# A change to a kernel

A Trainium2 kernel in raw Bass. Each change is traced through the code before it is run; then its result is given, and at the end why.

## The inputs

From the reference program:

~~~python
D_MODEL = 1024
BATCH = 1
SEQ = 256
DEPTH = 2
DEC_BATCH = 8
DEC_SEQ = 4
PAST_LEN = 256
PAGE_SIZE = 128
HEAD_DIM = 64
N_HEADS_A = D_MODEL // HEAD_DIM
MOBA_BLOCK = 256
MOBA_TOPK = 3
MOBA_QCHUNK = 128
DIL_GROUPS = ((128, 1), (512, 4), (2048, 16))
N_GROUPS_B = len(DIL_GROUPS)
N_HEADS_B = D_MODEL // (2 * HEAD_DIM)
W_MAX = max(w for w, _ in DIL_GROUPS)
ROT_DIM = HEAD_DIM // 4
ROPE_THETA = 500000.0
ATTN_SCALE = HEAD_DIM ** -0.5
D_FF = 2816
N_EXPERTS = 8
TOP_K = 2
D_FF_EXPERT = 3584
MOE_BLOCK = 128
N_A_LAYERS = DEPTH // 2
N_B_LAYERS = DEPTH - N_A_LAYERS
N_DENSE = (DEPTH + 1) // 2
N_MOE = DEPTH // 2
RMS_EPS = 1e-6
kernel_name = 'yoco_moba_dilated_moe_step'
~~~

The reference program's inputs, by name, type and shape:

~~~text
x_prompt: float32 [1, 256, 1024]
x_sample: float32 [8, 4, 1024]
cache_a_k: float32 [1, 20, 128, 16, 64]
cache_a_v: float32 [1, 20, 128, 16, 64]
cache_b_k: float32 [8, 256, 8, 64]
cache_b_v: float32 [8, 256, 8, 64]
page_table: int32 [8, 2]
norm_attn_a: float32 [1, 1024]
w_qkv_a: float32 [1, 1024, 3072]
qnorm_a: float32 [1, 64]
knorm_a: float32 [1, 64]
w_o_a: float32 [1, 1024, 1024]
norm_kv_b: float32 [1024]
w_kv_b: float32 [1024, 1024]
knorm_b: float32 [64]
norm_attn_b: float32 [1, 1024]
w_q_b: float32 [1, 1024, 1536]
qnorm_b: float32 [1, 64]
w_o_b: float32 [1, 512, 1024]
norm_ffn: float32 [2, 1024]
w_gu_dense: float32 [1, 1024, 5632]
w_down_dense: float32 [1, 2816, 1024]
w_router: float32 [1, 1024, 8]
w_gu_moe: float32 [1, 8, 1024, 7168]
w_down_moe: float32 [1, 8, 3584, 1024]
~~~

## The kernel

This version passes the check below. Parts that the changes do not touch are left out, as marked.

~~~python
import concourse.bass as bass
from concourse import mybir
from contextlib import ExitStack
F32 = mybir.dt.float32
F32R = mybir.dt.float32r
I32 = mybir.dt.int32
ALU = mybir.AluOpType
ACT = mybir.ActivationFunctionType
AXX = mybir.AxisListType.X
AXXY = mybir.AxisListType.XY
P = 128
D = 1024
KD = D // P
SEQ = 256
NSEQ, QLEN = 8, 4
NSAMP = NSEQ * QLEN
# ... lines 17 to 20 left out
DH = 64
# ... lines 22 to 24 left out
NE = 8
# ... lines 26 to 30 left out
TB = [(0, P), (P, P), (2 * P, NSAMP)]
# ... lines 32 to 37 left out
CAP, NG = 96, 3
HALF_W = (512, 384)
# ... lines 40 to 48 left out
for _name, _n in (("ident", P), ("headsum", 32), ("headspread", P), ("featsum", P), ("cos", T), ("sin", T), ("before", P),
                  ("ones", P), ("slots", P), ("expert", NE * 3), ("over", 2 * NE * 2), ("row0", 3 * NE), ("extra", NE), ("fold", NE),
# ... lines 51 to 69 left out
def build_program(nc, io):
    ctx = ExitStack()
    with ctx:
# ... lines 73 to 75 left out
        def sem(name):
            if name not in named:
                named[name] = ctx.enter_context(nc.semaphore(name))
            return named[name]
# ... lines 80 to 85 left out
        xT = sb("xT", [P, KD, T])
# ... lines 87 to 94 left out
        def con(name, rows=P):
            a, b = CONST[name]
            return cst[0:rows, a:b]
# ... lines 98 to 112 left out
        def attention(tag, nh, ng, nmask, off):
# ... lines 114 to 123 left out
            b["vraw"] = [in_raw(o, 1024, 2) if r else at(f"vraw{i}_{tag}", o, [P, 2, 512])[:, :, :] for i, (r, o) in enumerate(off["vraw"])]
            b["keys"] = [(in_raw(o, 4 * T, 1)[:, 0] if r else at(f"keys{i}_{tag}", o, [P, 4 * T])[:, :]).rearrange("p (b c n) -> p b c n", b=9, c=4)
                         for i, (r, o) in enumerate(off["keys"])]
# ... lines 127 to 163 left out
        def score_unit(b, k, g):
            t = next(i for i, js in enumerate(b["of"]) if k in js)
            first, n = b["of"][t][0], len(b["of"][t])
            return b["ng"] * first + n * g + k - first
# ... lines 168 to 177 left out
        def masked_place(b, unit):
            return next(i + 1 for i, (k, g) in enumerate(masked_order(b)) if score_unit(b, k, g) == unit)
        def masked_count(b, k):
            return max(i + 1 for i, (kk, _) in enumerate(masked_order(b)) if kk == k)
# ... lines 182 to 201 left out
        xtok = at("xtok", 0, [P, 3, D])
        act = at("act", 36864, [P, NG, 32 * KE])
        pm4 = at("pm4", 47616, [P, 3, NG, P])
        pmt4 = at("pmt4", 52224, [P, NG, T])
        sg = at("sg", 58368, [P, NG, 512])
        xg = at("xg", 64512, [P, NG, 32 * KD])
        out_rows = at("out_rows", 70656, [P, NG, 256])
        htok = at("htok", 12288, [P, 3, D])
        mixed = [at("mixed0", 12288, [P, 3, D]), at("mixed1", 24576, [P, 3, D])]
        zeros = at("zeros", 92928, [P, NG, 256])
        am = at("am", 78848, [P, NG, 512])
        pm = at("pm", 86016, [P, 3, P])
        xgs = at("xgs", 89088, [P, D])
        out_toks = at("out_toks", 73728, [P, D])
        rw = sb("rw", [P, KD, NE])
# ... lines 217 to 224 stand in the diff
        rowf = at("rowf", 93184, [P, 4, 3])
        rowi = at("rowi", 93312, [P, 4, 3], I32)
        mst = at("mst", 95264, [P, 3, 8])
        ovf = at("ovf", 95360, [P, 12, 2 * NE])
        tabf = at("tabf", 96128, [P, 16])
        tab = at("tab", 96192, [P, 16], I32)
        h_rows = nc.dram_tensor("h_rows", (NBLK + 1, CAP, D), F32, kind="Internal").ap()
        o_rows = nc.dram_tensor("o_rows", (NBLK + 1, CAP, D), F32, kind="Internal").ap()
        h_flat, o_flat = (x.rearrange("b s d -> (b s) d") for x in (h_rows, o_rows))
# ... lines 234 to 241 left out
        psum = ctx.enter_context(nc.psum_tensor("psum", [P, 8, 512], F32))
        ps = [psum[:, i, :] for i in range(8)]
# ... lines 244 to 267 left out
        def split_hi(eng, p, size):
# ... lines 269 to 271 left out
            nc.scalar.activation(whi[:, p % SPL, 0:size], raw[:, p % RAW, 0:size], ACT.Copy).then_inc(hi_ready, 1)
# ... lines 273 to 322 left out
        def key_load(eng, b, n, pages=None):
# ... lines 324 to 329 left out
            elif b["keys_after"][slot] is not None:
                eng.wait_ge(pieces_split, last_piece(b, b["keys_after"][slot]) + 1)
            if b is A:
# ... lines 333 to 360 left out
        def _(eng):
            eng.dma_start(cst[:, G0:NCONST], io["const"][:, G0:NCONST]).then_inc(sem("gains_loaded"), 16)
            eng.dma_start(xT[:, 0:KD // 2, :], io["xT"][:, 0:KD // 2, :]).then_inc(sem("x_loaded"), 16)
            eng.dma_start(xT[:, KD // 2:KD, :], io["xT"][:, KD // 2:KD, :]).then_inc(sem("x_rest"), 16)
# ... lines 365 to 414 left out
            def expert_loads(n, e, e_next, h_next, last=False):
                for q in range(RING, PER if last else PER + RING):
                    eng.wait_ge(pieces_used, PER * n + PRE + q - RING + 1)
                    expert_load(n, q, e if q < PER else e_next)
                    if q == RING + 2:
                        eng.wait_ge(sem("out_copied"), n + 1)
                        eng.dma_start(block_rows(o_rows, n), out_toks[0:CAP, :])\
                            .then_inc(sem("last_stored" if last else "out_stored"), 16)
                    if q == 20 and not last:
                        eng.wait_ge(sem("rows_moved"), 96)
                        eng.wait_ge(sem("xg_ready"), n + 1)
# ... lines 426 to 430 left out
            eng.wait_ge(sem("route_ready"), 3)
            over = entry(slice(T_N, T_N + 1), OVER)
            expert_loads(NE - 2, NE - 2, entry(slice(T_E, T_E + 1), NE - 1), entry(slice(T_H, T_H + 1), NBLK - 1))
            with eng.If(over == 0):
                expert_loads(NE - 1, NE - 1, None, None, last=True)
            with eng.Else():
# ... lines 437 to 441 left out
                expert_loads(OVER + NE - 1, NE - 1, None, None, last=True)
            for i in range(6):
                c, half = i // 2, i % 2
                t0, w = TB[c]
# ... lines 446 to 450 left out
        def _(eng):
            eng.dma_start(pgt[0:1, :], io["page_table"]).then_inc(sem("pages_loaded"), 16)
            eng.wait_ge(sem("x_loaded"), 16)
            for k in range(POOL_SQ):
                if k == KD // 2:
                    eng.wait_ge(sem("x_rest"), 16)
                nc.gpsimd.tensor_tensor(sq[:, k], xT[:, k], xT[:, k], ALU.mult).then_inc(sem("x_squared"), 1)
            eng.wait_ge(sem("pages_loaded"), 16)
            def cosine(b, r):
                eng.wait_ge(sem(f"gained_{b['tag']}"), r + 1)
                nc.gpsimd.tensor_tensor(b["dest"][r], b["gained"][r % 4], con("cos"), ALU.mult).then_inc(sem(f"waved_{b['tag']}"), 1)
            def sine(b, r):
                eng.wait_ge(sem(f"shuffled_{b['tag']}"), r + 1)
                nc.gpsimd.tensor_tensor(sq[:, 5 + r % 3], sq[:, 5 + r % 3], con("sin"), ALU.mult).then_inc(sem(f"waved_{b['tag']}"), 1)
# ... lines 465 to 512 left out
            def norm_add(tag, before):
                for k in range(1, KD):
                    if k == 1:
                        eng.wait_ge(sem("norm_squared"), norm_count(tag, 0) - POOL_SQ)
                    else:
                        eng.wait_ge(sem("norm_added"), before + k - 1)
# ... lines 519 to 586 left out
            eng.wait_ge(sem("rows_ready"), 6)
            eng.wait_ge(sem("route_ready"), 2)
            for c in range(3):
                w = TB[c][1]
                for i in range(2):
                    nc.gpsimd.indirect_dma_start(h_flat, bass.IndirectOffsetOnAxis(ap=rowi[0:w, i, c:c + 1], axis=0),
                                                 htok[0:w, c, :], None).then_inc(sem("rows_moved"), 16)
# ... lines 594 to 602 left out
        def _(eng):
# ... lines 604 to 617 left out
            def norm_total(tag, added):
                eng.wait_ge(sem("norm_added"), added)
                nc.tensor.matmul(ps[NORM_BANK[tag]][:, 0:T], con("featsum"), sq[:, 0], start=True, stop=True).then_inc(sem("norm_summed"), 1)
# ... lines 621 to 682 left out
            def turn_values(b, v):
# ... lines 684 to 689 left out
                for t0, n in TB:
                    ins = nc.tensor.transpose(ps[V_BANKS[v % 2]][0:n, t0:t0 + P], b["vT"][:, v, t0:t0 + n], con("ident"))
                ins.then_inc(sem(f"vtok_turned_{tg}"), 1)
            def attend(b):
# ... lines 694 to 696 left out
                def bank_free(k, g):
# ... lines 698 to 704 left out
                    elif ng == 1:
# ... lines 706 to 732 left out
                def turn_probs(k, kind):
# ... lines 734 to 750 left out
                    for c in range(2):
                        nc.tensor.transpose(bank[:, c * P:(c + 1) * P], p[:, c * P:(c + 1) * P], con("ident"))
                    w = P if kind == P_ else NSAMP
                    nc.tensor.transpose(bank[0:w, 2 * P:3 * P], p[:, 2 * P:2 * P + w], con("ident")).then_inc(sem(f"pt_turned_{tg}"), 1)
                def pair_values(ks, j):
# ... lines 756 to 762 left out
                    for c, t0, n in ((0, 0, 2 * P), (1, P, P)):
                        for i in range(2):
                            h = 2 * j + i
                            ins = nc.tensor.matmul(pv_out(b, j)[64 * i:64 * i + 64, t0:t0 + n], b["vtok"][:, c, h * DH:(h + 1) * DH],
# ... lines 767 to 769 left out
                def sample_values(k, z):
# ... lines 771 to 778 left out
                    for s in range(4):
                        n = 4 * z + s
                        slot = n % b["vring"]
                        for half in range(2):
                            for c in range(4):
                                at_ = 2 * P * s + P * half + 32 * c
                                ins = nc.tensor.matmul(out_bank[32 * c:32 * c + 32, 0:P], b["sblk"][:, at_:at_ + 32],
                                                       b["vraw"][slot][:, half, c * P:(c + 1) * P], start=False, stop=s == 3 and half == 1)
                        ins.then_inc(sem(f"spv_done_{tg}"), 1)
                pick = con("ident").rearrange("p (j s h q) -> p h s j q", j=4, s=4, h=2)
# ... lines 789 to 798 left out
                for t in range(n + lag + 2):
# ... lines 800 to 802 left out
                    elif kind == S_:
# ... lines 804 to 814 left out
                    elif kind2 == S_:
# ... lines 816 to 821 left out
            def router(part):
# ... lines 823 to 825 left out
                for c in range(4):
                    ins = nc.tensor.matmul(ps[6][32 * c:32 * c + 32, 0:T], rwg[:, 4 * part + c], xT[:, 4 * part + c], start=part == 0, stop=part == 1)
                if part == 1:
                    ins.then_inc(sem("routed"), 1)
            def residual(p0, tiles, tag, b, early=False):
                kn, xh, xl, tg = b["nj"], b["ohi"], b["olo"], b["tag"]
                per, groups = tiles[1], kn // 4
                first = 4 * (groups - 1)
                for m in range(2) if early else range(KD):
# ... lines 835 to 841 left out
                    for k in range(first) if early else range(first if m < 2 else 0, kn):
# ... lines 843 to 882 left out
            for m in range(KD):
                for part in range(2):
# ... lines 885 to 889 left out
                    elif part == 0:
# ... lines 891 to 900 left out
            residual(P_WOB, tiles_wob, "wob", B)
            def turn_rows(src, bank, i):
                half, c = i % 2, i // 2
                t0, w = TB[c]
                for u in range(4):
                    ins = nc.tensor.transpose(ps[bank][0:w, u * P:(u + 1) * P], src[:, 4 * half + u, t0:t0 + w], con("ident"))
                return ins
            def turn_gained(i):
# ... lines 909 to 922 stand in the diff
            ins.then_inc(sem("logits_turned"), 1)
            eng.wait_ge(sem("norm_added"), ROW_ADD + KD - 1)
# ... lines 925 to 944 stand in the diff
                for c, (t0, w) in enumerate(TB):
                    if c == 2:
                        eng.wait_ge(sem("y_added"), 2)
                    for r in range(NG):
                        for j in range(4):
                            row = slice(32 * j, 32 * j + 32)
                            ins = nc.tensor.matmul(ps[j + 4 * (c % 2)][0:w, 0:256], pmt4[row, r, t0:t0 + w],
                                                   out_rows[row, r, :], start=r == 0, stop=r == NG - 1)
                    ins.then_inc(sem("scattered"), 1)
            def one_hot_turn(r):
                if r == 0:
                    eng.wait_ge(sem("one_hot"), 2)
                if r == 2:
                    eng.wait_ge(sem("pmt_copied"), 1)
                for c, (t0, w) in enumerate(TB):
                    ins = nc.tensor.transpose(ps[(6, 7, 6)[r]][:, t0:t0 + w], pm4[0:w, c, r, :], con("ident", w)[:, 0:w])
                ins.then_inc(sem("one_hot_turned"), 1)
            def gather():
                eng.wait_ge(sem("one_hot"), 1)
                for c, (t0, w) in enumerate(TB):
# ... lines 965 to 994 stand in the diff
                        eng.wait_ge(sem("gated_up"), 6 * n + NG)
                    gate_or_up(n, q)
                    if last and q == 8:
                        eng.wait_ge(sem("out_copied"), n + 1)
                        one_hot_turn(0)
                        one_hot_turn(1)
                    if last and q == 11:
                        one_hot_turn(2)
                kk = 0
                for dq in range(EXP_DN):
                    q = EXP_GU + dq
                    take_expert(n, q)
                    if dq == 0:
                        eng.wait_ge(sem("act_ready"), 6 * n + NG)
                        eng.wait_ge(sem("out_copied"), n + 1)
                        if last:
                            eng.wait_ge(sem("pmt_copied"), NG)
                    for k in range(DN_CHUNKS[dq]):
                        if kk == 16:
                            eng.wait_ge(sem("act_ready"), 6 * n + 2 * NG)
                        for r in range(NG):
                            for j in range(4):
                                ins = nc.tensor.matmul(ps[6 + r // 2][32 * j:32 * j + 32, 256 * (r % 2):256 * (r % 2) + 256], act[:, r, 32 * kk:32 * kk + 32],
                                                       wexp[:, q % RING, k * D + 256 * j:k * D + 256 * j + 256],
                                                       start=kk == 0 and r != 1, stop=kk == KE - 1, skip_group_check=r < 2)
# ... lines 1020 to 1029 stand in the diff
            eng.wait_ge(sem("route_ready"), 3)
            over = eng.value_load(tab[0:1, T_N:T_N + 1], min_val=0, max_val=OVER)
            with eng.If(over == 0):
                expert(NE - 1, last=True)
                scatter()
            with eng.Else():
                with eng.Fori(0, OVER) as t:
                    expert(t + NE - 1)
                    expert_begin(t + NE)
                expert(OVER + NE - 1, last=True)
                scatter()
        @block.scalar
        def _(eng):
# ... lines 1043 to 1049 left out
            eps = con("eps")
            def square(k):
                nc.scalar.activation(sq[:, k], xT[:, k], ACT.Square).then_inc(sem("norm_squared"), 1)
# ... lines 1053 to 1055 left out
            def norm_hi(name, k, dst):
                nc.scalar.activation(dst[:, k], xT[:, k], ACT.Copy, scale=gain(name, k)).then_inc(sem("norm_hi_ready"), 1)
            def project(b, tiles, gains):
                nrot, nt, tg = b["nrot"], b["nrot"] + b["nv"], b["tag"]
                for m in range(nt):
                    if m % 2 == 0:
                        split_upto(b["pieces"] + m // 2 + 2)
                    if m < nrot:
# ... lines 1064 to 1070 left out
                        nc.scalar.activation(b["gained"][m % 4], ps[m % 4][:, 0:T], ACT.Copy, scale=gains(m))\
# ... lines 1072 to 1078 left out
            def copy_values(b, v):
# ... lines 1080 to 1084 left out
                nc.scalar.activation(b["vtok"][:, 0:2, v * P:(v + 1) * P], bank[:, 0:2 * P].rearrange("p (c n) -> p c n", c=2), ACT.Copy)
                nc.scalar.activation(b["vtok"][0:NSAMP, 2, v * P:(v + 1) * P], bank[0:NSAMP, 2 * P:3 * P], ACT.Copy)\
                    .then_inc(sem(f"vtok_done_{tg}"), 1)
            def attend(b):
                tg, nj, ng = b["tag"], b["nj"], b["ng"]
                def copy_probs(k, kind, u):
                    eng.wait_ge(sem(f"pt_turned_{tg}"), k + 1)
                    if kind == P_:
                        if u >= 4:
                            eng.wait_ge(sem(f"pv_done_{tg}"), u - 3)
                        nc.scalar.activation(b["pt"][:, u % 4, :], pt_bank(b, k)[:, 0:384], ACT.Copy).then_inc(sem(f"pt_copied_{tg}"), 1)
                        return
                    if u == 0:
                        eng.wait_ge(sem("sblk_cleared"), 1 if b is A else 2)
# ... lines 1099 to 1101 left out
                    nc.scalar.activation(b["spn"][0:NSAMP, :], pt_bank(b, k)[0:NSAMP, 2 * P:3 * P], ACT.Copy)
                    nc.scalar.activation(blk, pt_bank(b, k)[:, 0:2 * P].rearrange("p (k s x) -> p s k x", s=4, x=8), ACT.Copy)\
                        .then_inc(sem(f"pt_copied_{tg}"), 1)
                def exp(k, kind, u):
                    if k >= b["ps"] and ng == 1:
                        eng.wait_ge(sem(f"pt_turned_{tg}"), k - b["ps"] + 1)
# ... lines 1108 to 1110 left out
                    if kind == P_:
                        eng.wait_ge(sem(f"maxed_{tg}"), u + 1)
                        st = b["st"][:, u % 4]
                        for i, (lo, hi) in enumerate(((0, P), (P, 384))):
# ... lines 1115 to 1120 left out
                def normalise(k, u):
# ... lines 1122 to 1124 left out
                    nc.scalar.activation(p[:, 0:P], p[:, 0:P], ACT.Copy, scale=st[:, 16:17])
                    nc.scalar.activation(p[:, P:384], p[:, P:384], ACT.Copy, scale=st[:, 17:18]).then_inc(sem(f"probs_{tg}"), 1)
                def scale_out(z):
                    eng.wait_ge(sem(f"spv_done_{tg}"), 4 * (z + 1))
                    nc.scalar.activation(b["pvs"][:, :], ps[b["s_bank"]][:, 0:P], ACT.Copy, scale=b["sst"][:, z % 2, 8:9])                        .then_inc(sem("so_scaled"), 1)
                def sample_high(z):
                    eng.wait_ge(sem("picked"), b["z0"] + z + 1)
                    t0, j0 = SEQ + 16 * (z // (nj // 4)), 4 * z % nj
                    nc.scalar.activation(b["ohi"][:, j0:j0 + 4, t0:t0 + 16].rearrange("p j (s q) -> p j s q", q=QLEN),
                                         ps[b["s_bank"]][:, 0:64].rearrange("p (s j q) -> p j s q", s=4, j=4), ACT.Copy).then_inc(sem("so_high"), 1)
                def output_high(j):
                    eng.wait_ge(sem(f"pv_done_{tg}"), 2 * j + 2)
                    nc.scalar.activation(b["ohi"][:, j, 0:SEQ], pv_out(b, j), ACT.Copy).then_inc(sem(f"o_copied_{tg}"), 1)
# ... lines 1138 to 1141 left out
                def output(t):
# ... lines 1143 to 1145 left out
                    elif kind == S_:
# ... lines 1147 to 1151 left out
                for t in range(len(b["units"]) + 5):
                    now = jobs_of(b, t)
                    kind4, i4 = unit_at(b, t - 4)
                    if ng == 1:
                        if kind4 == S_:
                            sample_high(i4)
                        before = jobs_of(b, t - 1)
                        for k in before[0:1]:
# ... lines 1160 to 1166 left out
                        for k in before[1:2]:
                            copy_job(k)
                        output(t - 2)
                    else:
                        prompts = [k if k not in b["late"] else None for k in jobs_of(b, t - 1) if b["jobs"][k][0] == P_]
                        before = jobs_of(b, t - 2)
                        for k in prompts[0:1]:
                            if k is not None:
                                normalise(k, b["jobs"][k][1])
                        for k in before[0:1]:
# ... lines 1177 to 1182 left out
                        for k in before[1:2]:
                            copy_job(k)
                        for k in prompts[1:2]:
                            if k is not None:
# ... lines 1187 to 1202 left out
            for m in range(KD):
                if m % 2 == 0:
                    split_upto(P_WO + m // 2 + 2)
                elif m == 5:
# ... lines 1207 to 1212 left out
            for i in range(GU_P // 2 + 1):
# ... lines 1214 to 1220 left out
                if i >= 1:
                    for s in range(2):
                        t = 2 * (i - 1) + s
                        eng.wait_ge(sem("gated"), t + 1)
                        nc.scalar.activation(gh[:, t], gate_u[:, t % 4], ACT.Copy).then_inc(sem("act_hi"), 1)
# ... lines 1226 to 1237 left out
            for k in range(KD):
                eng.wait_ge(sem("added"), added("wob", k + 1))
                nc.scalar.activation(sq[:, k], xT[:, k], ACT.Square).then_inc(sem("norm_squared"), 1)
# ... lines 1241 to 1243 left out
            nc.scalar.activation(lg, ps[6][:, 0:T], ACT.Copy).then_inc(sem("logits_copied"), 1)
            eng.wait_ge(sem("mst_ready"), 1)
            eng.wait_ge(sem("rows_summed"), 1)
            nc.scalar.activation(mst[:, 0:2, 1], ps[5][:, 0:2], ACT.Sqrt, bias=eps, scale=1.0 / D)
            nc.scalar.activation(mst[0:NSAMP, 2, 1:2], ps[5][0:NSAMP, 2:3], ACT.Sqrt, bias=con("eps", NSAMP), scale=1.0 / D).then_inc(sem("column_ready"), 1)
            eng.wait_ge(sem("row_factor"), 1)
            eng.wait_ge(sem("v_stored"), 64)
            for i in range(6):
                half, c = i % 2, i // 2
                w = TB[c][1]
# ... lines 1254 to 1264 stand in the diff
                    .then_inc(sem(tag), 1)
            def expert(n, last=False):
                def silu(half, r):
                    wd = HALF_W[half]
                    eng.wait_ge(pieces_used, PER * n + PRE + 16 * half + 8)
                    if half == 1:
                        eng.wait_ge(sem("gated_up"), 6 * n + r + 1)
                    nc.scalar.activation(sg[:, r, 0:wd], ps[r][:, 0:wd], ACT.Silu).then_inc(sem("silu_done"), 1)
                nc.scalar.activation(qs[:, 0:1], eps, ACT.Silu)
                eng.wait_ge(pieces_used, PER * n + PRE)
                eng.wait_ge(sem("out_stored"), 16 * n + 16)
                for r in range(NG):
                    for j in range(4):
                        row = slice(32 * j, 32 * j + 32)
                        ins = nc.scalar.activation(out_toks[32 * r:32 * r + 32, 256 * j:256 * j + 256],
                                                   ps[6 + r // 2][row, 256 * (r % 2):256 * (r % 2) + 256], ACT.Copy)
                ins.then_inc(sem("out_copied"), 1)
                for r in range(NG):
                    silu(0, r)
                if last:
                    for r in range(NG):
                        eng.wait_ge(sem("one_hot_turned"), r + 1)
# ... lines 1287 to 1294 stand in the diff
                expert(n)
            eng.wait_ge(sem("route_ready"), 3)
            over = eng.value_load(tab[0:1, T_N:T_N + 1], min_val=0, max_val=OVER)
            def finish(last):
                expert(last, last=True)
                eng.wait_ge(pieces_used, PER * last + PER + PRE)
                eng.wait_ge(sem("last_stored"), 16)
                for i in range(2):
# ... lines 1303 to 1305 left out
            with eng.Else():
                with eng.Fori(0, OVER) as t:
                    expert(t + NE - 1)
                finish(OVER + NE - 1)
        @block.vector
        def _(eng):
# ... lines 1312 to 1320 left out
            def chain(ins):
                steps[0] += 1
                ins.then_inc(sem("vector_step"), 1)
                eng.wait_ge(sem("vector_step"), steps[0])
            V = nc.vector
            def norm_lo(tag, name, k, xh, xl):
                eng.wait_ge(sem("norm_hi_ready"), norm_count(tag, k))
                V.scalar_tensor_tensor(out=xl[:, k], in0=xT[:, k], scalar=gain(name, k), in1=xh[:, k].bitcast(F32), op0=ALU.mult, op1=ALU.subtract)\
                    .then_inc(sem("norm_lo_ready"), 1)
            def norm_factor(tag, dst):
                eng.wait_ge(sem("norm_root"), NORMS[tag] + 1)
                chain(V.reciprocal(dst[:, 0], rt[:, 0]))
            def head_floor(tag, dst):
                norm_factor(tag, dst)
                chain(V.scalar_tensor_tensor(out=rt[:, 0], in0=rt[:, 0], scalar=EPS, in1=rt[:, 0], op0=ALU.mult, op1=ALU.mult))
            def factors(b, g):
# ... lines 1337 to 1340 left out
                chain(V.reciprocal(rt[:, 1], rt[:, 1]))
                chain(V.tensor_copy(b["parts"][:, :], rt[:, 1]))
                V.scalar_tensor_tensor(out=b["parts"][:, :], in0=b["parts"][:, :].bitcast(F32), scalar=con("lowrow"), in1=rt[:, 1],
                                       op0=ALU.mult, op1=ALU.add).then_inc(sem(f"head_step_{tg}"), 1)
            def project(b, tiles):
                nrot, nt, tg = b["nrot"], b["nrot"] + b["nv"], b["tag"]
                for m in range(nt + 3):
# ... lines 1348 to 1364 left out
                    if m % 4 == 2 and 1 <= m // 4 <= (4 if b is A else 3):
# ... lines 1366 to 1373 left out
                    if m < nt and m % 2 == 0 and (b is A or m < nt - 2):
                        split_upto(b["pieces"] + m // 2 + 2)
                    if b is B and m == nt - 3:
                        factors(b, nrot // 4 - 1)
                        split_upto(b["pieces"] + nt // 2 + 1)
            def attend(b):
# ... lines 1380 to 1385 left out
                def masked_groups(k, u, gs):
                    st = b["st"][:, u % 4]
                    if ng > 1 and k >= b["ps"]:
                        eng.wait_ge(sem(f"pt_turned_{tg}"), k - b["ps"] + 1)
                    for g in gs:
                        eng.wait_ge(sem(f"scored_{tg}"), score_unit(b, k, g) + 1)
                        for i, (lo, hi) in enumerate(((0, P), (P, 384))):
# ... lines 1393 to 1401 left out
                def probabilities(k, u):
# ... lines 1403 to 1408 left out
                    chain(ins)
# ... lines 1410 to 1412 left out
                def late_probabilities(k, u):
                    st, p = b["st"][:, u % 4], b["p"][:, k % b["ps"]]
                    if k in b["vector_adds"]:
                        for g in range(1, ng):
                            chain(V.tensor_tensor(p[:, 0, :], p[:, 0, :], p[:, g, :], ALU.add))
# ... lines 1418 to 1433 left out
                            eng.wait_ge(sem(f"pt_turned_{tg}"), k - b["ps"] + 1)
# ... lines 1435 to 1446 left out
                def sample_low(z):
                    eng.wait_ge(sem("so_high"), b["z0"] + z + 1)
                    t0, j0 = SEQ + 16 * (z // groups), 4 * z % nj
                    high = b["ohi"][:, j0:j0 + 4, t0:t0 + 16].bitcast(F32).rearrange("p j (s q) -> p j s q", q=QLEN)
                    V.tensor_tensor(b["olo"][:, j0:j0 + 4, t0:t0 + 16].rearrange("p j (s q) -> p j s q", q=QLEN),
                                    ps[b["s_bank"]][:, 0:64].rearrange("p (s j q) -> p j s q", s=4, j=4), high, ALU.subtract)\
                        .then_inc(sem(f"so_copied_{tg}"), 1)
                def prompt_low(j):
                    eng.wait_ge(sem(f"o_copied_{tg}"), j + 1)
                    if j == 0:
                        eng.wait_ge(sem("k_stored"), 32 if b is A else 64)
# ... lines 1458 to 1462 left out
                def probs_job(k):
# ... lines 1464 to 1466 left out
                    else:
                        sample_probs(k, u)
                        if u + 1 < 2 * groups and b is A:
                            new_keys(eng, V.tensor_copy, b, u + 1)
                        if u == groups - 1 and b is A:
                            query_block(eng, V.tensor_copy, b, 1)
                if b is A:
# ... lines 1474 to 1476 left out
                for t in range(len(b["units"]) + 5):
                    now, before = jobs_of(b, t), jobs_of(b, t - 1)
                    low = unit_at(b, t - (3 if ng == 1 else 4))
                    kind4, i4 = unit_at(b, t - 4)
                    if ng == 1:
                        for k in before[1:2]:
# ... lines 1483 to 1491 left out
                    else:
# ... lines 1493 to 1498 left out
                        for k in before:
# ... lines 1500 to 1509 left out
                        for k in before:
                            if k in b["late"] and k not in b["vector_adds"]:
                                late_probabilities(k, b["jobs"][k][1])
                        if low[0] == P_ and not set(before) & set(b["vector_adds"]):
# ... lines 1514 to 1516 left out
                if b is A:
                    eng.wait_ge(sem("v_stored"), 32)
            def add_tile(m, tag):
                V.tensor_tensor(xT[:, m], xT[:, m], ps[m % 4][:, 0:T], ALU.add).then_inc(sem("added"), 1)
# ... lines 1521 to 1530 left out
            V.tensor_copy(spreads[:, :], con("headspread")).then_inc(sem("spreads_ready"), 1)
            project(A, tiles_a)
            attend(A)
            for m in range(KD):
# ... lines 1535 to 1541 left out
                elif m == 5:
# ... lines 1543 to 1582 left out
            chain(V.memset(rwg[:, :, :], 0.0))
            V.tensor_tensor(rwg[:, :, 0:NE], rw[:, :, :], cst[:, g1:g1 + KD].unsqueeze(2).to_broadcast([P, KD, NE]), ALU.mult).then_inc(sem("router_scaled"), 1)
# ... lines 1585 to 1587 left out
            V.memset(sel[:, :, :], 0.0)
            chain(V.memset(mst[:, :, :], 1.0))
            V.memset(mst[:, :, 0], 0.0).then_inc(sem("mst_ready"), 1)
            for m in range(KD):
                eng.wait_ge(tile_sem(tiles_wob, m), tile_count(tiles_wob, m))
                add_tile(m, "wob")
                V.tensor_scalar(hn[:, m], xT[:, m], cst[:, g1 + m:g1 + m + 1], None, ALU.mult).then_inc(sem("x_gained"), 1)
            def s3(i, rows=P):
                return sel[0:rows, i, :].rearrange("p (c e) -> p c e", e=NE)
            def bc(col):
                return mst[:, :, col:col + 1].to_broadcast([P, 3, NE])
            iota = con("expert").rearrange("p (c e) -> p c e", e=NE)
            def first_max(src, top, onehot):
                chain(V.tensor_reduce(mst[:, :, top], s3(src), AXX, ALU.max))
                chain(V.tensor_tensor(s3(2), s3(src), bc(top), ALU.is_ge))
                chain(V.scalar_tensor_tensor(out=s3(3), in0=s3(2), scalar=-64.0, in1=iota, op0=ALU.mult, op1=ALU.add))
                chain(V.tensor_reduce(mst[:, :, 7], s3(3), AXX, ALU.min))
                chain(V.tensor_tensor(s3(onehot), s3(3), bc(7), ALU.is_equal))
            eng.wait_ge(sem("logits_turned"), 1)
            V.tensor_copy(sel[:, 1, 0:16], ps[7][:, 0:16])
            chain(V.tensor_copy(sel[0:NSAMP, 1, 16:24], ps[7][0:NSAMP, 16:24]))
# ... lines 1609 to 1611 left out
            chain(V.scalar_tensor_tensor(out=s3(7), in0=s3(4), scalar=-3.0e38, in1=s3(1), op0=ALU.mult, op1=ALU.add))
            first_max(7, 6, 5)
            V.tensor_tensor(sel[:, 0, 0:16], sel[:, 4, 0:16], sel[:, 5, 0:16], ALU.add)
            V.tensor_tensor(sel[0:NSAMP, 0, 16:24], sel[0:NSAMP, 4, 16:24], sel[0:NSAMP, 5, 16:24], ALU.add).then_inc(sem("chosen"), 1)
# ... lines 1616 to 1618 left out
            for c, (t0, w) in enumerate(TB):
                ins = V.scalar_tensor_tensor(out=pslot[0:w, c, 0:NE], in0=ps[7][0:w, 32 + 8 * c:40 + 8 * c], scalar=1.0,
                                             in1=sel[0:w, 0, 8 * c:8 * c + 8], op0=ALU.add, op1=ALU.mult)
            chain(ins)
            def one_hot(e):
                for c, (t0, w) in enumerate(TB):
                    ins = V.tensor_scalar(pm[0:w, c, :], con("slots", w), pslot[0:w, c, e:e + 1], None, ALU.is_equal)
                ins.then_inc(sem("one_hot"), 1)
            def one_hot_last():
                for c, (t0, w) in enumerate(TB):
                    for r in range(NG):
                        ins = V.tensor_scalar(pm4[0:w, c, r, :].rearrange("p (j s) -> p j s", j=4),
                                              con("slots", w)[:, 32 * r:32 * r + 32].unsqueeze(1).to_broadcast([w, 4, 32]),
                                              pslot[0:w, c, NE - 1:NE], None, ALU.is_equal)
                ins.then_inc(sem("one_hot"), 1)
            def add_mixed(j, c):
                w = TB[c][1]
                ins = V.scalar_tensor_tensor(out=xtok[0:w, c, :], in0=mixed[j][0:w, c, :], scalar=mst[0:w, c, 6 + j:7 + j], in1=xtok[0:w, c, :],
                                             op0=ALU.mult, op1=ALU.add)
                if c == 2:
                    chain(ins)
            def add_rows(i):
                c, half = i // 2, i % 2
                w = TB[c][1]
                if i == 0:
                    eng.wait_ge(sem("route_ready"), 4)
                eng.wait_ge(sem("scattered"), c + 1)
                y = xtok[0:w, c, 512 * half:512 * half + 512].rearrange("p (j d) -> p j d", j=2)
                src = psum[0:w, 4 * (c % 2) + 2 * half:4 * (c % 2) + 2 * half + 2, 0:256]
                V.scalar_tensor_tensor(out=y, in0=src, scalar=gslot[0:w, c, NE - 1:NE], in1=y, op0=ALU.mult, op1=ALU.add)\
                    .then_inc(sem("y_added"), 1)
            one_hot(0)
            chain(V.tensor_tensor(mst[:, :, 3], mst[:, :, 6], mst[:, :, 5], ALU.subtract))
            V.tensor_tensor(mst[:, :, 3], mst[:, :, 3], mst[:, :, 2], ALU.mult).then_inc(sem("mst_ready"), 1)
            ov = lambda i: ovf[:, i, :]
            ovb = CONST["over"][0]
# ... lines 1655 to 1663 stand in the diff
            j0 = CONST["slots"][0]
            eng.wait_ge(sem("route_ready"), 1)
            chain(V.tensor_tensor_scan(ov(2), ov(1), ov(0), 0.0, ALU.mult, ALU.add))
            starts = ov(2).rearrange("p (e b) -> p e b", b=2)[:, :, 0]
            V.scalar_tensor_tensor(out=ovf[:, 3, 0:NE], in0=starts, scalar=float(CAP), in1=con("extra"), op0=ALU.mult, op1=ALU.add)
            V.tensor_tensor(s3(10), pslot[:, :, :], con("row0").rearrange("p (c e) -> p c e", e=NE), ALU.add)
            chain(V.tensor_scalar(s3(8), pslot[:, :, :], CAP + 0.5, None, ALU.is_gt))
            chain(V.tensor_tensor(s3(8), s3(8), ovf[:, 3, 0:NE].unsqueeze(1).to_broadcast([P, 3, NE]), ALU.mult))
            chain(V.tensor_tensor(s3(10), s3(10), s3(8), ALU.add))
            V.tensor_tensor(s3(8), s3(4), s3(10), ALU.mult)
            chain(V.tensor_tensor(s3(9), s3(5), s3(10), ALU.mult))
            V.tensor_reduce(rowf[:, 0, :], s3(8), AXX, ALU.add)
            chain(V.tensor_reduce(rowf[:, 1, :], s3(9), AXX, ALU.add))
            chain(V.tensor_scalar(rowf[:, 2:4, :], rowf[:, 0:2, :], float(CAP), None, ALU.add))
            V.tensor_copy(rowi.rearrange("p k c -> p (k c)"), rowf.rearrange("p k c -> p (k c)")).then_inc(sem("route_ready"), 1)
            chain(V.tensor_reduce(tabf[:, T_N:T_N + 1], ov(0), AXX, ALU.max))
            V.tensor_scalar(tabf[:, T_N:T_N + 1], tabf[:, T_N:T_N + 1], float(OVER), None, ALU.mult)
            chain(V.tensor_tensor(fours(0), four(ov(2)), cst[:, j0:j0 + OVER].unsqueeze(2).to_broadcast([P, OVER, 16]), ALU.is_equal))
            chain(V.tensor_tensor(fours(0), fours(0), four(ov(0)), ALU.mult))
            chain(V.tensor_reduce(ovf[:, 4, 0:OVER], fours(0), AXX, ALU.add))
            chain(V.tensor_tensor(fours(80), fours(0), four(ov_e), ALU.mult))
            chain(V.tensor_reduce(ovf[:, 5, 0:OVER], fours(80), AXX, ALU.add))
            V.tensor_scalar(tabf[:, T_E:T_E + OVER], ovf[:, 5, 0:OVER], NE - 1.0, None, ALU.add)
            V.memset(tabf[:, T_H + OVER:T_H + OVER + 1], NBLK - 1.0)
            chain(V.scalar_tensor_tensor(out=ovf[:, 6, 0:OVER], in0=cst[:, j0:j0 + OVER], scalar=-(OVER + 1.0), in1=ovf[:, 4, 0:OVER],
                                         op0=ALU.add, op1=ALU.mult))
            chain(V.tensor_scalar(tabf[:, T_H:T_H + OVER], ovf[:, 6, 0:OVER], NBLK - 1.0, None, ALU.add))
            V.tensor_copy(tab[:, :], tabf[:, :]).then_inc(sem("route_ready"), 1)
            eng.wait_ge(sem("column_ready"), 2)
            chain(V.tensor_scalar(mst[:, :, 5], mst[:, :, 4], 1.0, None, ALU.add))
            chain(V.reciprocal(mst[:, :, 6], mst[:, :, 5]))
            chain(V.tensor_tensor(mst[:, :, 7], mst[:, :, 6], mst[:, :, 4], ALU.mult))
# ... lines 1696 to 1702 stand in the diff
                    V.transpose(act[:, r, 32 * k0:32 * k0 + wd], am[:, r, 0:wd]).then_inc(sem("act_ready"), 1)
                def gate_up(half, r):
                    wd = HALF_W[half]
                    eng.wait_ge(sem("silu_done"), 6 * n + NG * half + r + 1)
                    eng.wait_ge(pieces_used, PER * n + PRE + 16 * half + 16)
                    if half == 1 or not first:
                        eng.wait_ge(sem("act_ready"), 6 * n + NG * half)
                    V.tensor_tensor(am[:, r, 0:wd], sg[:, r, 0:wd], ps[NG + r][:, 0:wd], ALU.mult).then_inc(sem("gated_up"), 1)
                if last:
                    one_hot_last()
# ... lines 1713 to 1719 stand in the diff
                    for r in range(NG):
# ... lines 1721 to 1726 stand in the diff
                    for r in range(NG):
                        for j in range(4):
# ... lines 1729 to 1735 stand in the diff
            with eng.If(over == 0):
                expert(NE - 1, last=True)
                for i in range(6):
                    add_rows(i)
            with eng.Else():
                steps[0] = before_last
                with eng.Fori(0, OVER) as t:
                    expert(t + NE - 1)
                expert(OVER + NE - 1, last=True)
                for i in range(6):
                    add_rows(i)
def constants():
# ... lines 1748 to 1759 left out
    half = DH // 8
    cos, sin = np.ones((P, T), np.float32), np.zeros((P, T), np.float32)
    inv = (500000.0 ** (-2.0 * np.arange(half, dtype=np.float32) / (2 * half))).astype(np.float32)
    pos = np.concatenate([np.arange(SEQ), np.tile(PAST + np.arange(QLEN), NSEQ)]).astype(np.float32)
    ang = (pos[None, :] * inv[:, None]).astype(np.float32)
    for h in range(0, P, DH):
        for o, sign in ((0, -1.0), (half, 1.0)):
            cos[h + o:h + o + half] = np.cos(ang)
            sin[h + o:h + o + half] = sign * np.sin(ang)
    put("cos", cos)
    put("sin", sin)
    put("before", i[:, None] < i[None, :])
    put("ones", 1.0)
    put("slots", (i[None, :] + 1.0) * np.ones((P, 1)))
    put("fold", i[:, None] % 32 == np.arange(NE)[None, :])
    put("expert", np.tile(np.arange(NE), 3)[None, :] * np.ones((P, 1)))
    over = np.concatenate([np.repeat(np.arange(NE), 2) - (NE - 1.0), np.tile([1.0 * CAP, 2.0 * CAP], NE)])
    put("over", over[None, :] * np.ones((P, 1)))
    block = np.where(np.arange(NE) < NE - 1, np.arange(NE), NBLK - 1)
    put("row0", np.tile(1.0 * CAP * block - 1.0, 3)[None, :] * np.ones((P, 1)))
    put("extra", (1.0 * CAP * (NE - 3 - block))[None, :] * np.ones((P, 1)))
    put("eps", EPS)
    return c
def masks():
# ... lines 1784 to 1800 left out
    for g, (win, dil) in enumerate(((128, 1), (512, 4), (2048, 16))):
# ... lines 1802 to 1806 left out
    return tuple(np.where(m, 0.0, NEG).astype(np.float32) for m in (ma, mb))
# ... lines 1808 to 1818 left out
def kernel(x_prompt, x_sample, cache_a_k, cache_a_v, cache_b_k, cache_b_v, page_table,
# ... lines 1820 to 1836 left out
    arrays = dict(
        xT=np.ascontiguousarray(x.reshape(T, KD, P).transpose(2, 1, 0)), const=const, mask_a=mask_a, mask_b=mask_b,
# ... lines 1839 to 1856 left out
~~~

## The check

Each version is built for the chip and then run in the instruction-level simulator with its race detector on. The run must end, and the outputs must be finite and agree with the reference within bounds. A version can fail by a data race, a semaphore race, a deadlock, NaN or inf, wrong values, a read of memory that it has not written, or a refusal by the build. The simulator fills memory that was never written with NaN and refuses most reads of bytes that still belong to an earlier tile.

## Change 1, to the kernel above

~~~diff
--- before.py
+++ after.py
@@ -217,8 +217,8 @@
         rwg = at("rwg", 96256, [P, KD, 32])
         ovw = at("ovw", 96256, [P, 256])
         lg = rt[:, 1, :]
-        FIRST_BANKS = (5, 0)
-        HN_BANK, X_BANK = (0, 1, 2, 3, 4, 6), (1, 2, 3, 4, 6, 7)
+        FIRST_BANKS = (0, 1, 5)
+        HN_BANK = (0, 1, 2, 3, 4, 6)
         sel = at("sel", 93696, [P, 12, 3 * NE])
         pslot = at("pslot", 94848, [P, 3, NE])
         gslot = at("gslot", 94944, [P, 3, NE])
@@ -909,14 +909,8 @@
                 if i == 0:
                     eng.wait_ge(sem("x_gained"), KD)
                 turn_rows(hn, HN_BANK[i], i).then_inc(sem("gained_turned"), 1)
-            def turn_raw(i):
-                eng.wait_ge(sem("rows_ready"), (2, 3, 4, 5, 6, 6)[i])
-                if i == 5:
-                    eng.wait_ge(sem("route_ready"), 1)
-                turn_rows(xT, X_BANK[i], i).then_inc(sem("x_turned"), 1)
             router(1)
             turn_gained(0)
-            turn_gained(1)
             eng.wait_ge(sem("logits_copied"), 1)
             for c, (t0, w) in enumerate(TB):
                 ins = nc.tensor.matmul(ps[7][0:w, 8 * c:8 * c + 8], lg[:, t0:t0 + w], con("fold"), start=True, stop=True)
@@ -925,20 +919,15 @@
             for c, (t0, w) in enumerate(TB):
                 ins = nc.tensor.matmul(ps[5][0:w, c:c + 1], sq[:, 0, t0:t0 + w], con("ones")[:, 0:1], start=True, stop=True)
             ins.then_inc(sem("rows_summed"), 1)
-            for i in range(2, 6):
+            for i in range(1, 6):
                 turn_gained(i)
             eng.wait_ge(sem("chosen"), 1)
-            for c, (t0, w) in enumerate(TB):
-                for d in range(c + 1):
-                    wd = TB[d][1]
-                    tri = con("before" if d == c else "ones", wd)[:, 0:w]
-                    ins = nc.tensor.matmul(ps[7][0:w, 32 + 8 * c:40 + 8 * c], tri, sel[0:wd, 0, 8 * d:8 * d + 8], start=d == 0, stop=d == c)
+            nc.tensor.matmul(ps[7][:, 32:56], con("before"), sel[:, 0, 0:24], start=True, stop=False, skip_group_check=True)
             for d in range(3):
-                wd = TB[d][1]
-                ins = nc.tensor.matmul(ps[7][:, 56:64], con("ones", wd), sel[0:wd, 0, 8 * d:8 * d + 8], start=d == 0, stop=d == 2)
+                n = 3 - d
+                ins = nc.tensor.matmul(ps[7][:, 40 + 8 * d:64].rearrange("p (c e) -> p c e", e=NE), con("ones"),
+                                       sel[:, 0, 8 * d:8 * d + 8].unsqueeze(1).to_broadcast([P, n, NE]), start=False, stop=d == 2, skip_group_check=True)
             ins.then_inc(sem("placed"), 1)
-            turn_raw(0)
-            turn_raw(1)
             def scatter():
                 eng.wait_ge(sem("pmt_copied"), NG)
                 eng.wait_ge(sem("last_copied"), 2)
@@ -965,30 +954,33 @@
                     eng.wait_ge(sem("rows_ready"), 2 * c + 2)
                     for r in range(NG):
                         for j in range(4):
-                            ins = nc.tensor.matmul(ps[FIRST_BANKS[r // 2]][32 * j:32 * j + 32, 256 * (r % 2):256 * (r % 2) + 256],
-                                                   pm[0:w, c, 32 * r:32 * r + 32], htok[0:w, c, 256 * j:256 * j + 256],
-                                                   start=c == 0 and r != 1, stop=c == 2, skip_group_check=r < 2)
-                ins.then_inc(sem("rows_gathered"), 1)
+                            ins = nc.tensor.matmul(ps[FIRST_BANKS[r]][32 * j:32 * j + 32, 0:256],
+                                                   pm[0:w, c, 32 * r:32 * r + 32], htok[0:w, c, 256 * j:256 * j + 256], start=c == 0, stop=c == 2)
+                        if c == 2:
+                            ins.then_inc(sem("rows_gathered"), 1)
             def take_expert(n, q):
                 before = PRE // RAW if q % RING < RAW else 0
                 eng.wait_ge(exp_loaded[q % RING], 16 * (PER // RING) * n + 16 * (before + q // RING + 1))
-            def gate_or_up(n, q):
+            def gate_or_up(n, q, first=False):
                 half, part, k = q // 16, q // 8 % 2, q % 8
                 wd = HALF_W[half]
                 take_expert(n, q)
                 for r in range(NG):
+                    if q == 0 and first and r < NG - 1:
+                        eng.wait_ge(sem("first_rows"), r + 1)
+                    elif q == 0 and first:
+                        eng.wait_ge(sem("xg_ready"), 1)
                     for j in range(4):
                         ins = nc.tensor.matmul(ps[NG * part + r][32 * j:32 * j + 32, 0:wd], xg[:, r, 32 * k:32 * k + 32],
                                                wexp[:, q % RING, wd * j:wd * j + wd], start=k == 0, stop=k == KD - 1)
                 ins.then_inc(pieces_used, 1)
-            def expert_begin(n):
-                eng.wait_ge(sem("xg_ready"), n + 1)
+            def expert_begin(n, first=False):
+                if not first:
+                    eng.wait_ge(sem("xg_ready"), n + 1)
                 for q in range(8):
-                    gate_or_up(n, q)
+                    gate_or_up(n, q, first)
             def expert(n, last=False):
                 for q in range(8, EXP_GU):
-                    if q == 8:
-                        eng.wait_ge(sem("x_rows"), 6)
                     if q == 16:
                         eng.wait_ge(sem("silu_done"), 6 * n + NG)
                     if q == 24:
@@ -1020,10 +1012,7 @@
                         kk += 1
                     ins.then_inc(pieces_used, 1)
             gather()
-            for i in range(2, 6):
-                turn_raw(i)
-            eng.wait_ge(sem("x_rows"), 2)
-            expert_begin(0)
+            expert_begin(0, first=True)
             for n in range(NE - 1):
                 expert(n)
                 expert_begin(n + 1)
@@ -1254,11 +1243,6 @@
                 eng.wait_ge(sem("gained_turned"), i + 1)
                 nc.scalar.activation(htok[0:w, c, 512 * half:512 * half + 512], ps[HN_BANK[i]][0:w, :], ACT.Copy, scale=mst[0:w, c, 2:3])\
                     .then_inc(sem("rows_ready"), 1)
-            def copy_raw(i):
-                half, c = i % 2, i // 2
-                w = TB[c][1]
-                eng.wait_ge(sem("x_turned"), i + 1)
-                nc.scalar.activation(xtok[0:w, c, 512 * half:512 * half + 512], ps[X_BANK[i]][0:w, :], ACT.Copy).then_inc(sem("x_rows"), 1)
             def out_copy(i, tag):
                 r0, nr = 2 * i, 2 - i
                 nc.scalar.activation(out_rows[:, r0:r0 + nr, :].rearrange("p r d -> p (r d)"), ps[6 + i][:, 0:256 * nr], ACT.Copy)\
@@ -1287,8 +1271,6 @@
                         nc.scalar.activation(pmt4[:, r, :], ps[(6, 7, 6)[r]][:, 0:T], ACT.Copy).then_inc(sem("pmt_copied"), 1)
                 for r in range(NG):
                     silu(1, r)
-            for i in range(6):
-                copy_raw(i)
             eng.wait_ge(sem("mst_ready"), 2)
             nc.scalar.activation(mst[:, :, 4], mst[:, :, 3], ACT.Exp).then_inc(sem("column_ready"), 1)
             for n in range(NE - 1):
@@ -1655,9 +1637,9 @@
             ov_e, ov_b = cst[:, ovb:ovb + 16], cst[:, ovb + 16:ovb + 32]
             cnt = ps[7][:, 56:64].unsqueeze(2).to_broadcast([P, NE, 2])
             V.tensor_tensor(ov(0).rearrange("p (e b) -> p e b", b=2), cnt, ov_b.rearrange("p (e b) -> p e b", b=2), ALU.is_gt).then_inc(sem("route_ready"), 1)
-            eng.wait_ge(sem("rows_gathered"), 1)
-            V.transpose(xg[:, 0:2, :].rearrange("p r n -> p (r n)"), ps[FIRST_BANKS[0]][:, 0:512])
-            V.transpose(xg[:, 2, :], ps[FIRST_BANKS[1]][:, 0:256]).then_inc(sem("xg_ready"), 1)
+            for r in range(NG):
+                eng.wait_ge(sem("rows_gathered"), r + 1)
+                V.transpose(xg[:, r, :], ps[FIRST_BANKS[r]][:, 0:256]).then_inc(sem("first_rows") if r < NG - 1 else sem("xg_ready"), 1)
             def fours(lo):
                 return ovw[:, lo:lo + 16 * OVER].rearrange("p (j x) -> p j x", j=OVER)
             four = lambda a: a.unsqueeze(1).to_broadcast([P, OVER, 16])
@@ -1696,7 +1678,14 @@
             V.tensor_tensor(s3(2), s3(4), bc(6), ALU.mult)
             chain(V.tensor_tensor(s3(3), s3(5), bc(7), ALU.mult))
             V.tensor_tensor(gslot[:, :, :], s3(2), s3(3), ALU.add).then_inc(sem("route_ready"), 1)
-            def expert(n, first=False, last=False):
+            def turn_tokens(c):
+                t0, w = TB[c]
+                for u in range(w // 32):
+                    for q in range(4):
+                        ins = V.transpose(xtok[32 * u:32 * u + 32, c, :].rearrange("t (k q f) -> t k q f", q=4, f=32)[:, :, q],
+                                          xT[32 * q:32 * q + 32, :, t0 + 32 * u:t0 + 32 * u + 32])
+                chain(ins)
+            def expert(n, first=False, last=False, tokens=None):
                 def turn(half, r):
                     wd, k0 = HALF_W[half], 16 * half
                     eng.wait_ge(sem("gated_up"), 6 * n + NG * half + r + 1)
@@ -1713,7 +1702,6 @@
                 for half in range(2):
                     if half == 1 and last:
                         eng.wait_ge(sem("rows_moved"), 192)
-                        eng.wait_ge(sem("x_rows"), 6)
                         eng.wait_ge(sem("route_ready"), 4)
                         for i in range(6):
                             add_mixed(i // 3, i % 3)
@@ -1721,6 +1709,8 @@
                         gate_up(half, r)
                     for r in range(NG):
                         turn(half, r)
+                    if half == 0 and tokens is not None:
+                        turn_tokens(tokens)
                 if not last:
                     eng.wait_ge(pieces_used, PER * n + PRE + EXP_GU)
                     eng.wait_ge(sem("xg_loaded"), 16 * n + 16)
@@ -1729,7 +1719,7 @@
                             ins = V.transpose(xg[32 * j:32 * j + 32, r, :], xgs[32 * r:32 * r + 32, 256 * j:256 * j + 256])
                     ins.then_inc(sem("xg_ready"), 1)
             for n in range(NE - 1):
-                expert(n, first=n == 0)
+                expert(n, first=n == 0, tokens=n - 1 if 1 <= n <= 3 else None)
             eng.wait_ge(sem("route_ready"), 3)
             over = eng.value_load(tab[0:1, T_N:T_N + 1], min_val=0, max_val=OVER)
             before_last = steps[0]
~~~

### Trace

1. Hunks in order.
 - Constants: `FIRST_BANKS` becomes (0, 1, 5), and `X_BANK` goes.
 - PE: `turn_raw` goes, and `turn_gained(1)` moves after `rows_summed`.
 - PE: the placement matmuls become one product on ps[7] 32:56 plus three broadcast products ending at column 64.
 - PE: `gather` uses three banks and increments `rows_gathered` three times. The first gate pass waits on `first_rows` and `xg_ready`.
 - PE: the `x_rows` waits go.
 - Scalar: `copy_raw` goes.
 - Vector: three separate transposes into xg, a new `turn_tokens` writing xtok in experts 1 to 3, and the `x_rows` wait goes.

2. Moved `turn_gained(1)`. It writes bank 1. `turn_gained(0)` has already waited `x_gained` 8, which follows all eight `add_tile` reads of ps[m % 4] on the vector queue. Scalar waits `gained_turned` i+1, still issued in the order 0 to 5. PE needs `logits_copied` and `norm_added` in between. Scalar increments `logits_copied` before it waits for any turned row, so no cycle forms.

3. Placement arithmetic. `before` is 1 where row < column, so the first matmul gives each chunk its in-chunk prefix in 32:40, 40:48 and 48:56. d=0 adds chunk 0's total to 40:64 (n=3), d=1 adds chunk 1's to 48:64 (n=2), and d=2 adds chunk 2's to 56:64 (n=1). Chunk 1 gets d=0, chunk 2 gets d=0 and 1, and the count gets all three. This matches the old sums.

4. Are columns 56:64 stale, since no matmul starts there? The first matmul has start=True. The Trainium skill's PSUM page says this clears the written bits over the whole 2 KiB bank in the quadrants written. M is 128, so all four quadrants are cleared. d=0 then overwrites 56:64 and accumulates on 40:56. The logits in 0:24 keep their data, and vector read them before `chosen`.

5. Are rows 32 to 127 of chunk 2 in sel row 0 defined? `V.memset(sel[:, :, :], 0.0)` covers them, and only `sel[0:NSAMP, 0, 16:24]` is written later. They contribute zeros. The `ones` and `before` slices are 128 wide. The broadcast shapes [P, n, 8] match the outputs, with at most 24 columns in one bank. Columns 32:56 never see a stop=True of their own. `skip_group_check=True` is on all four matmuls, and hardware gives stop no effect.

6. Gather banks. At c=0 PE waits `rows_ready` 2, so scalar has read banks 0 and 1 (`HN_BANK` 0 and 1). Bank 5 held the row sums. Scalar read them before its row copies in queue order, so `rows_ready` covers that too. Each (r, j) starts at c=0 and stops at c=2 in its own bank and quadrant, so no start wipes another group. The increments come at c=2 for r=0, 1, 2, giving 1, 2, 3.

7. Vector transposes. r=0 waits for 1 and reads bank 0 while PE may be writing bank 1. r=1 reads bank 1 while PE writes bank 5. r=2 reads bank 5 after PE is past it. The increments are `first_rows` 1, `first_rows` 2, `xg_ready` 1. `xg_ready` still reaches n+1 as sync expects.

8. First gate pass, q=0. r=0 waits `first_rows` 1, then writes bank 0, which vector has finished reading. r=1 waits 2 and writes bank 1. r=2 waits `xg_ready` 1 and writes bank 2, whose HN copy finished under `rows_ready` 6. For q=1..7 everything is already ordered. At q=8..15 the banks are 3, 4 and 5: banks 3 and 4 are covered by `rows_ready` 6, and bank 5 by `xg_ready` 1. The removed `x_rows` wait protected only raw copies that no longer exist.

9. Banks 6 and 7 without the raw copies. The first down projection waits `act_ready` 3 and `out_copied` 1. Vector's count read of ps[7] precedes `act_ready` in its queue, so PE's overwrite is safe without the old `route_ready` 1 wait.

10. Scalar's n=0 `out_toks` copy reads ps[6] and ps[7]. Is it ordered with PE's placement writes? Scalar waits `mst_ready` 2, which vector increments after reading pslot, itself after `placed`. HN bank 6 was read by scalar itself, so the writes are ordered.

11. Is that same scalar read ordered with vector's `cnt` read of ps[7]? Formerly `x_turned` 6 followed `route_ready` 1. Now the printed chain ends at `mst_ready` 2, just before the count read. Two engines could read bank 7 together, and the PSUM page counts overlapping reads as a collision. In time, the count instruction follows the increment after only operand setup. Scalar must first do the Exp, a Silu, and eight copies out of bank 6 before its first bank 7 read, each of them on the order of 0.2 µs or more. The overlap is very unlikely, and no bytes are written. What gives `out_stored` its first 16 is left out, so an additional order cannot be judged. This stays a residual risk.

12. Contents read there. Bank 7 rows 0:32 formerly held raw rows, while rows 32:128 already relied on earlier phases for the same columns. The n=0 result is a leading dummy store, so stale values are harmless.

13. `turn_tokens` indexing. The input xT[32q+f, k, t0+32u+t] has shape [32, 8, 32]. The output is xtok[32u+t, c, 128k+32q+f], also [32, 8, 32]. Feature 128k+p lives on partition p of xT, so the blockwise 32×32 transpose gives the right element. For c=0 and 1, u runs 0..3 (16 instructions each). For c=2, w=32 and u=0 (4 instructions). Partition starts are multiples of 32, and differing input and output starts already occur in the xgs transposes. There is one SBUF input, so the two-input quadrant hang does not arise. The three-dimensional operands are new for this call; each innermost run is exactly one 32 block.

14. Lifetimes. xtok occupies bytes 0 to 12288 and htok starts at 12288. The old writer, scalar, first waited `v_stored` 64. Vector now reaches expert 1 after `rows_gathered`, which follows PE's `rows_ready` waits, which follow that scalar wait. xT is its own allocation, last written in `add_tile` on the vector queue.

15. Order to the consumer. tokens = 0, 1, 2 for n = 1, 2, 3, so all three chunks exist before the last expert. `chain(ins)` waits for the last transpose of each chunk, and vector is in-order, so `add_mixed` reads landed data. The chain calls are in the unrolled loop, outside `Fori`, and `before_last = steps[0]` is taken after them, so both branches start with matching counts.

16. Weighing. Values, semaphore counts and bank reuse all close. The riskiest new access is the vector transpose from xT into xtok, closed by `chain(ins)` and the queue order. What remains is the read-read pair on bank 7 and whether the builder takes the three-dimensional transpose. Neither is shown to fail, so the forecast is a pass.

Verdict before the run: it passes the check (chance of passing: 75 in 100).

### Result

The version failed with a data race.

~~~text
PsumBankConflict: PSUM bank conflict (core 0): Activation READ(psum) and the earlier DVE READ(psum) both use PSUM bank 7, partitions 0-31, and nothing orders them: the earlier instruction is DVE instruction #716 and engine Activation is only synchronized with DVE instructions through #715.
Prior Instruction I-17332 : DVE TensorTensor out=[dt.float32@ovf_134_set:[[192, 128], [1, 16]]] in=[dt.float32@psum_set+3640:[[4096, 128], [1, 8], [0, 2]], dt.float32@cst_set+1416:[[1518, 128], [1, 16]]] op=AluOpType.is_gt  update:S[route_ready]++1
Current Instruction I-15644 : ACT Activation out=[dt.float32@out_toks_125_set+65536:[[1024, 32], [1, 256]]] in=[dt.float32@psum_set+3584:[[4096, 32], [1, 256]], 0, 1, 0] func=ActivationFunctionType.Copy 
~~~

## Trying a fix

Step 11 found this pair: I-15644 is scalar's n=0 `out_toks` copy at psum+3584, I-17332 vector's `cnt` read at +3640, bank 7. DVE #716 is the count and #715 the `mst_ready` increment; removing `copy_raw` cut the order. Scalar must wait `route_ready` 1.

~~~diff
--- before.py
+++ after.py
@@ -1274,4 +1274,5 @@
             eng.wait_ge(sem("mst_ready"), 2)
             nc.scalar.activation(mst[:, :, 4], mst[:, :, 3], ACT.Exp).then_inc(sem("column_ready"), 1)
+            eng.wait_ge(sem("route_ready"), 1)
             for n in range(NE - 1):
                 expert(n)
~~~

The wait puts every later scalar read of bank 7 behind the count that performs the first `route_ready` increment. Vector needs nothing from scalar between `mst_ready` 2 and that increment, so no cycle forms, and its later increments follow the counted one in queue order. What remains is a later fault that this stop hid, such as the tenants of `xtok` before `turn_tokens` or a left-out line that relied on the raw copies. Chance of passing: 84 in 100.

The patched version passed the check.

The passing run confirms that one `route_ready` wait orders the pair and that no fault was hidden behind it; the patched version was not run on a chip. The patch cures the fault and keeps the whole change. Expert 0's Silu and bank 6 copies now also wait for the count, as they did before the change through `copy_raw(5)`.

## Why change 1 failed

Two engines' accesses to one PSUM bank and quadrant need an order even when both only read: the message demands it, and the Trainium skill's PSUM page says overlapping ScalarE and VectorE reads raise `PSUM_COLLISION` and mostly return wrong data. Before the change `turn_raw(5)` waited `route_ready` 1 and `copy_raw(5)` waited its `x_turned` 6. Harm on a chip needs a real overlap; whether it would occur is unclear (not run).

The trace in hindsight. Step 11 found the exact pair and the lost chain, "Now the printed chain ends at `mst_ready` 2, just before the count read", and then dismissed it by estimated durations: "The overlap is very unlikely, and no bytes are written". Neither point orders anything. The check runs with a race detector and lists a data race as a failure, so it asks for an ordering, not a likely separation. The PSUM page cited in that same step counts reads against reads.

The one wait that step 11 leaves open is `out_stored`, whose first 16 is left out; the message shows that it gave no order past DVE #715. Step 16 then wrote "Neither is shown to fail", although step 11 had found no printed order for the pair. Its "Values, semaphore counts and bank reuse all close" is false for bank 7.

Step 8's claim that the removed `x_rows` wait protected only raw copies holds for PE's own banks; the loss was on scalar, where the chain through `x_turned` went. The queried three-dimensional transpose did not stop the build, and the patched version passed with it.

To carry over. When a change removes a copy stage between engines, list every order its waits carried indirectly, and for each pair of accesses by two engines to one PSUM bank and quadrant require a semaphore chain between them, whether they read or write. A gap closed only by estimated durations counts as unordered.
